# A change to a kernel

A Trainium2 kernel in raw Bass. Each change is traced through the code before it is run; then its result is given, and at the end why.

## The inputs

From the reference program:

~~~python
D_MODEL = 1024
BATCH = 1
SEQ = 1024
DEPTH = 1
DEC_BATCH = 8
DEC_SEQ = 4
PAST_LEN = 256
PAGE_SIZE = 128
N_META = 16
ATT_WIDTH = D_MODEL // 2
POOL_WIDTH = D_MODEL - ATT_WIDTH
N_ATT_HEADS = 4
HEAD_DIM = ATT_WIDTH // N_ATT_HEADS
QK_DIM = HEAD_DIM // 2
ROPE_DIM = QK_DIM // 4
ROPE_THETA = 500000.0
POOL_WINDOWS = (2, 4, 8, 16)
N_POOL_GROUPS = len(POOL_WINDOWS)
POOL_GROUP_DIM = POOL_WIDTH // N_POOL_GROUPS
POOL_STATE = max(POOL_WINDOWS) - 1
IN_WIDTH = 3 * ATT_WIDTH + POOL_WIDTH
N_KEYS = 128
N_EXPERTS = N_KEYS * N_KEYS
PEER_HEADS = 8
PEER_QDIM = 256
PEER_HALF = PEER_QDIM // 2
PEER_TOPK = 16
PEER_BLOCK = 128
Q_BLOCK = 128
EPS = 1e-6
NEG = -1e30
kernel_name = 'hymba_diffattn_pool_peer_step'
_drawn_inputs = setup_inputs
def setup_inputs(seed: int = 0) -> dict:
    key = jax.random.key(seed)
    ks = jax.random.split(key, 26)
    f32 = jnp.float32
    n_pages = PAST_LEN // PAGE_SIZE
    n_pool = (DEC_BATCH * n_pages * 5) // 4
    nrm = lambda k, s, sc: jax.random.normal(k, s, f32) * sc
    gain = lambda k, s: 1.0 + 0.05 * jax.random.normal(k, s, f32)
    perm = jax.random.permutation(ks[5], n_pool)[:DEC_BATCH * n_pages]
    return {
        'x_prompt': nrm(ks[0], (BATCH, SEQ, D_MODEL), 1.0),
        'x_sample': nrm(ks[1], (DEC_BATCH, DEC_SEQ, D_MODEL), 1.0),
        'cache_k': nrm(ks[2], (DEPTH, n_pool, PAGE_SIZE, N_ATT_HEADS, 2 * QK_DIM), 1.0),
        'cache_v': nrm(ks[3], (DEPTH, n_pool, PAGE_SIZE, N_ATT_HEADS, HEAD_DIM), 1.0),
        'state_pool': nrm(ks[4], (DEPTH, DEC_BATCH, POOL_STATE, POOL_WIDTH), 1.0),
        'page_table': perm.reshape(DEC_BATCH, n_pages).astype(jnp.int32),
        'meta_tokens': nrm(ks[6], (N_META, D_MODEL), 1.0),
        'norm1_g': gain(ks[7], (DEPTH, D_MODEL)),
        'w_in': nrm(ks[8], (DEPTH, D_MODEL, IN_WIDTH), D_MODEL ** -0.5),
        'q_norm_g': gain(ks[9], (DEPTH, QK_DIM)),
        'k_norm_g': gain(ks[10], (DEPTH, QK_DIM)),
        'lambda_q1': nrm(ks[11], (DEPTH, QK_DIM), 0.1),
        'lambda_k1': nrm(ks[12], (DEPTH, QK_DIM), 0.1),
        'lambda_q2': nrm(ks[13], (DEPTH, QK_DIM), 0.1),
        'lambda_k2': nrm(ks[14], (DEPTH, QK_DIM), 0.1),
        'subln_g': gain(ks[15], (DEPTH, HEAD_DIM)),
        'w_pool': nrm(ks[16], (DEPTH, N_POOL_GROUPS, POOL_GROUP_DIM, POOL_GROUP_DIM), POOL_GROUP_DIM ** -0.5),
        'b_pool': nrm(ks[17], (DEPTH, N_POOL_GROUPS, POOL_GROUP_DIM), 0.02),
        'pool_scale': gain(ks[18], (DEPTH, POOL_WIDTH)),
        'w_out': nrm(ks[19], (DEPTH, D_MODEL, D_MODEL), D_MODEL ** -0.5),
        'norm2_g': gain(ks[20], (DEPTH, D_MODEL)),
        'w_query': nrm(ks[21], (DEPTH, D_MODEL, PEER_HEADS * PEER_QDIM), D_MODEL ** -0.5),
        'sub_keys': nrm(ks[22], (DEPTH, PEER_HEADS, 2, N_KEYS, PEER_HALF), PEER_HALF ** -0.5),
        'w_u': nrm(ks[23], (DEPTH, N_EXPERTS, D_MODEL), D_MODEL ** -0.5),
        'w_v': nrm(ks[24], (DEPTH, N_EXPERTS, D_MODEL), 0.3),
    }
def setup_inputs(seed=0):
    import zlib
    import numpy as np
    out = dict(_drawn_inputs(seed))
    spreads = {}
    factors = {'b_pool': 3.407}
    for name, (base, spread) in spreads.items():
        noise = np.random.default_rng([zlib.crc32(name.encode()), seed]).standard_normal(out[name].shape)
        drawn = base * np.exp(spread * noise) if base else spread * noise
        out[name] = __import__('jax').numpy.asarray(drawn.astype(out[name].dtype))
    for name, factor in factors.items():
        out[name] = (out[name] * factor).astype(out[name].dtype)
    return out
~~~

## The kernel

This version passes the check below. Parts that the changes do not touch are left out, as marked.

~~~python
import math
from contextlib import ExitStack
import concourse.bass as bass
from concourse import mybir
import numpy as np
F32 = mybir.dt.float32
BF16 = mybir.dt.bfloat16
I32 = mybir.dt.int32
U32 = mybir.dt.uint32
ALU = mybir.AluOpType
ACT = mybir.ActivationFunctionType
AX = mybir.AxisListType
P = 128
# ... lines 14 to 16 left out
HEADS = 4
QK = 64
ROPE = QK // 4
# ... lines 20 to 23 left out
SEQS = 8
NEW = 4
PAST = 256
PAGE = 128
PAGES = PAST // PAGE
TILES = 9
LAST = TILES - 1
TAIL = META + SEQ - LAST * P
ROWS8 = TAIL + SEQS * NEW
KEYS = LAST * P
KTW = KEYS + ROWS8
# ... lines 35 to 39 left out
GROUPS = 2 * PH
# ... lines 41 to 44 left out
LAM_INIT = 0.8 - 0.6 * math.exp(-0.3 * 0)
SLOTS = 5
GRP = 4
SW = PAST + ROWS8
FOLD = 64
ROWSF = FOLD + ROWS8
TOPU = 10
_SHORT = -PICKS % SLOTS
# ... lines 53 to 66 stand in the diff
    flip_x1 = (x1 + 1, x1 + 2)
    r2 = x1 + 2
    route = x1 + 3
    take = (route + DC, route + 2 * DC, route + 3 * DC, route + 4 * DC)
# ... lines 71 to 76 stand in the diff
class Counter:
    def __init__(self, eng):
        self.eng, self.count = eng, {}
    def __call__(self, sem, more=1):
# ... lines 81 to 83 left out
        for sem, n in self.count.items():
            self.eng.sem_inc(sem, -n)
        self.count = {}
def build(nc, x, xT, g1T, w_in, gqk, cs, mt, mst, state, w_pool, b_poolT, scaleT, wqT, skT, g2T, g2b, lams,
          rows01, w_out, subT, mask, mext, msam, ktc, vc, pages, wuv, iota,
          y_all, k_all, v_all, p_last, state_old):
    with ExitStack() as ctx:
# ... lines 91 to 94 left out
        def sem(name):
            return ctx.enter_context(nc.semaphore(name))
# ... lines 97 to 100 left out
        KT = sb("KT", HEADS * KTW)
# ... lines 102 to 108 left out
        ext = sb("ext", 2 * ROWS8 + P)
        emask = sb("emask", ROWS8)
        ident = sb("ident", P)
        fold_id = sb("fold_id", ROWS8)
# ... lines 113 to 117 left out
        dots = sb("dots", SLOTS)
        gel = sb("gel", SLOTS)
# ... lines 120 to 127 left out
        att = maskw
        w_route = big2[:, :].rearrange("p (c n) -> p c n", c=DC)
        KT3 = KT[:, :].rearrange("p (h n) -> p h n", h=HEADS)
# ... lines 131 to 148 left out
        e0, e1, aT, x1n = (work[:, a:a + 1024] for a in (0, 1024, 2048, 3072))
        scores = work[:, 0:2048].rearrange("p (g n) -> p g n", g=GROUPS)
# ... lines 151 to 153 left out
        qT = qpw[:, 0:512].rearrange("p (h n) -> p h n", h=HEADS)
# ... lines 155 to 162 left out
        ex0, ex1, exT = ext[:, 0:ROWS8], ext[:, ROWS8:2 * ROWS8], ext[:, 2 * ROWS8:]
# ... lines 164 to 188 left out
        Y = pb("Y", 1024)
        S0 = pb("S0", 1024)
        S1 = pb("S1", 1024)
        T = pb("T", 512)
        O = pb("O", 512)
        S = [S0, S1]
# ... lines 195 to 199 left out
        pe_own, act_own, dve_own, pool_own = sem("pe_own"), sem("act_own"), sem("dve_own"), sem("pool_own")
        c_w_in = [sem(f"c_w_in{c}") for c in range(DC)]
        c_act = sem("c_act")
        c_dve = sem("c_dve")
# ... lines 204 to 242 left out
        x1n_free = sem("x1n_free")
        mask_in = sem("mask_in")
# ... lines 245 to 247 left out
        s_ready = sem("s_ready")
        nm_ready, exp_ready = sem("nm_ready"), sem("exp_ready")
        a_ready, a_used = sem("a_ready"), sem("a_used")
        t_free, t_ready = sem("t_free"), sem("t_ready")
# ... lines 252 to 272 left out
        dot_ready = sem("dot_ready")
        diag_ready = sem("diag_ready")
        y_ready = sem("y_ready")
        y_free = sem("y_free")
# ... lines 277 to 283 stand in the diff
        @block.sync
        def _(sp):
            n = Counter(sp)
# ... lines 287 to 306 left out
            for c in range(DC):
                sp.dma_start(w_in_sb[:, c, :], w_in[c]).then_inc(c_w_in[c], 16)
                if c == 1:
                    sp.dma_start(hgqk, gqk).then_inc(c_dve, 16)
                    sp.dma_start(bpT, b_poolT).then_inc(c_dve, 16)
                    sp.dma_start(scT, scaleT).then_inc(c_dve, 16)
# ... lines 313 to 318 stand in the diff
                    sp.dma_start(hwp, w_pool).then_inc(c_pe, 16)
                    sp.dma_start(hst[0:SEQS * STATE, :], state).then_inc(c_pe, 16)
                    sp.dma_start(hmst[0:SEQS * STATE, :], mst).then_inc(c_pe, 16)
# ... lines 322 to 327 left out
            with sp.Fori(0, LAST // 2) as j:
# ... lines 329 to 333 left out
            head_store(LAST, 0)
# ... lines 335 to 338 left out
            sp.wait_ge(folded, n(folded))
            sp.dma_start(w_out_sb, w_out.rearrange("(c p) n -> p c n", p=P)).then_inc(wo_in, 16)
            def a_load(t):
# ... lines 342 to 349 stand in the diff
                for g in range(SEQS // GRP):
                    sp.dma_start(msam_sb[g], msam[g]).then_inc(sam_in, 16)
                sp.dma_start(sam_q.rearrange("p h n -> p (h n)"), qp_dram[LAST][:, 0:512]).then_inc(sam_in, 16)
                for i in range(2 * SEQS):
                    g, what, b = i // (2 * GRP), (ktc, vc)[i // GRP % 2], i % GRP
                    sp.wait_ge(kv_free, n(kv_free))
                    for j in range(PAGES):
                        at = (GRP * g + b) * PAGES + j
                        page = sp.value_load(pt[0:1, at:at + 1], min_val=0, max_val=ktc.shape[0] - 1)
# ... lines 359 to 363 left out
            def y_out(t):
                r = tile_rows(t)
                sp.wait_ge(y_store, n(y_store))
                sp.dma_start(y_all[t][0:r, :], (aT if r == P else e0)[0:r, :]).then_inc(stored, 16)
# ... lines 368 to 380 stand in the diff
            y_out(LAST)
        @block.gpsimd
        def _(pool):
            n = Counter(pool)
            pool.memset(ident[:, :], 0.0).then_inc(pool_own, 1)
            pool.memset(hp[1], 0.0).then_inc(p0_ready, 1)
            pool.wait_ge(pool_own, n(pool_own))
            pool.affine_select(out=ident[:, :], in_=ident[:, :], compare_op=ALU.not_equal, fill=1.0,
# ... lines 389 to 392 left out
            for base in (0, -FOLD):
                pool.affine_select(out=fold_id[:, :], in_=fold_id[:, :], compare_op=ALU.not_equal, fill=1.0,
                                   base=base, pattern=[[-1, ROWS8]], channel_multiplier=1).then_inc(pool_own, 1)
# ... lines 396 to 400 left out
            def head(par):
                pool.wait_ge(xT_in[par], n(xT_in[par], 16))
                v = hxT[par].rearrange("p (c n) -> p c n", c=DC)
                pool.tensor_tensor(v, v, hg1.unsqueeze(2).to_broadcast([P, DC, P]), ALU.mult).then_inc(pool_own, 1)
                pool.wait_ge(pool_own, n(pool_own))
                pool.sem_inc(xg_ready, 1)
            with pool.Fori(0, LAST // 2):
                head(0)
                head(1)
                n.settle()
            head(0)
            pool.sem_inc(head_over, 1)
            n.settle()
            def gather(r, steps):
                for k in range(steps):
# ... lines 416 to 419 left out
                    pool.wait_ge(slot_free[SLOT[k]], n(slot_free[SLOT[k]]))
                    pool.indirect_dma_start(ring[SLOT[k]][0:r, :], None, wuv,
                                            bass.IndirectOffsetOnAxis(ap=idx_c[0:r, k:k + 1], axis=0)
                                            ).then_inc(landed[SLOT[k]], 16)
                n.settle()
            with pool.Fori(0, LAST):
# ... lines 426 to 428 left out
        def _(pe):
            n = Counter(pe)
            def head(par, first=False, last=False):
                pe.wait_ge(xg_ready, n(xg_ready))
                for q in range(4):
                    pe.wait_ge(z_free, n(z_free))
                    for c in range(DC):
                        if first and q == 0:
                            pe.wait_ge(c_w_in[c], n(c_w_in[c], 16))
                        mm = pe.matmul(zbank[q], hxT[par][:, c * P:(c + 1) * P],
                                       w_in_sb[:, c, q * 512:(q + 1) * 512], start=(c == 0), stop=(c == DC - 1))
                    mm.then_inc(z_ready, 1)
                pe.wait_ge(qk_ready, n(qk_ready))
                pe.wait_ge(qTp_free, n(qTp_free))
                for h in range(HEADS):
                    mm = pe.transpose(qTp[:, h * P:(h + 1) * P], hqk[par][:, h * P:(h + 1) * P], ident[:, :])
                mm.then_inc(qTp_ready, 1)
                pe.wait_ge(kTp_free, n(kTp_free))
                for h in range(HEADS):
                    mm = pe.transpose(kTp[:, h * P:(h + 1) * P], hqk[par][:, 512 + h * P:512 + (h + 1) * P], ident[:, :])
                mm.then_inc(kTp_ready, 1)
                pe.wait_ge(p_ready, n(p_ready))
                pe.wait_ge(mt_in[par], n(mt_in[par], 16))
                for g in range(4):
                    s = slice(g * P, (g + 1) * P)
                    pe.matmul(dTp[:, s], hp[par][:, s], hmt[par][:, s], start=True, stop=False)
                    mm = pe.matmul(dTp[:, s], hp[1 - par][:, s], hmt[par][:, 512 + g * P:512 + (g + 1) * P],
                                   start=False, stop=not last)
                    if last:
                        r = SEQS * STATE
                        mm = pe.matmul(dTp[:, s], hst[0:r, s], hmst[0:r, s], start=False, stop=True)
                mm.then_inc(dTp_ready, 1)
                pe.wait_ge(dT_ready, n(dT_ready))
                pe.wait_ge(py_free, n(py_free))
                for g in range(4):
                    s = slice(g * P, (g + 1) * P)
                    mm = pe.matmul(pyp[:, s], hwp[:, s], hdT[:, s], start=True, stop=True)
                mm.then_inc(py_ready, 1)
                pe.wait_ge(pe_done, n(pe_done))
                pe.sem_inc(in_free, 1)
# ... lines 469 to 471 left out
            head(0, first=True)
            head(1)
            n.settle()
            with pe.Fori(1, LAST // 2):
                head(0)
                head(1)
                n.settle()
            head(0, last=True)
# ... lines 480 to 482 left out
            for j in range(GROUPS):
# ... lines 484 to 486 left out
                bank = S[j % 2]
                for c in range(DC):
                    mm = pe.matmul(bank[:, c * P:(c + 1) * P], wqT_sb[:, j, c * P:(c + 1) * P], skT_sb[:, j, :],
                                   start=True, stop=True)
                mm.then_inc(fold_ready, 1)
# ... lines 492 to 495 left out
            def scores_of(h, u, last):
                c, m = divmod(u, 2)
                r = slice(QK * c, QK * c + QK)
                if h == 0 and u == 0:
                    pe.wait_ge(qp_in, n(qp_in, 16))
                if u == 0:
                    pe.wait_ge(s_free, n(s_free))
                    if last:
                        pe.wait_ge(t_free, n(t_free))
                mm = pe.matmul(S[c][:, m * 512:(m + 1) * 512], qT[r, h, :], KT3[r, h, m * 512:(m + 1) * 512],
                               start=True, stop=True)
                if last and m == 1:
                    mm = pe.matmul(T[:, c * ROWS8:(c + 1) * ROWS8], qT[r, h, :], KT3[r, h, KEYS:KTW],
                                   start=True, stop=True)
                    if c == 0:
                        mm.then_inc(pe_own, 1)
                        pe.wait_ge(pe_own, n(pe_own))
                if m == 1 and last and c == 1:
                    mm.then_inc(s_ready, 2)
# ... lines 515 to 520 stand in the diff
                for i in range(4):
# ... lines 522 to 530 stand in the diff
                    pe.sem_inc(a_used, 1)
                    if h == 0:
                        pe.wait_ge(o_free, n(o_free))
                for b in (2 * u, 2 * u + 1):
                    mm = pe.matmul(O[:, h * P:(h + 1) * P], aT[:, b * P:(b + 1) * P], V3[:, b, h * P:(h + 1) * P],
                                   start=(b == 0), stop=(b == LAST - 1) and not last, skip_group_check=True)
                if u == 3 and last:
                    mm = pe.matmul(O[:, h * P:(h + 1) * P], exT[0:ROWS8, :], V3[0:ROWS8, LAST, h * P:(h + 1) * P],
                                   start=False, stop=True, skip_group_check=True)
                if u == 3 and h == HEADS - 1:
                    mm.then_inc(o_ready, 1)
            def sample_scores(b):
# ... lines 543 to 545 left out
                for h in range(HEADS):
                    lo = P + P * h - (bl * 32 + h * 8)
                    w = QZ[:, lo:lo + P]
                    a, z = (bl == 0 and h == 0), (bl == GRP - 1 and h == HEADS - 1)
                    for i in range(PAGES):
                        pe.matmul(sam_s[:, i * P:(i + 1) * P], w, sam_kv[b % 2][:, (i * HEADS + h) * P:(i * HEADS + h + 1) * P],
                                  start=a and i == 0, stop=z, skip_group_check=True)
                    mm = pe.matmul(sam_s[:, PAST:SW], w, KT3[:, h, KEYS:KTW], start=False, stop=z,
                                   skip_group_check=True)
                mm.then_inc(qz_free, 1)
            def sample_flip():
                pe.wait_ge(sam_a, n(sam_a))
                pe.wait_ge(t_free, n(t_free))
                pe.transpose(T[:, 0:P], Ps[:, 0:P], ident[:, :])
                pe.transpose(T[:, P:2 * P], Ps[:, P:2 * P], ident[:, :])
                pe.transpose(T[0:ROWS8, 2 * P:3 * P], Ps[:, 2 * P:SW], ident[:, :]).then_inc(t_ready, 1)
            def sample_values(b):
                pe.wait_ge(qz_ready, n(qz_ready))
                pe.wait_ge(kv_in[b % 2], n(kv_in[b % 2], 32))
                for h in range(HEADS):
                    z = b == SEQS - 1
                    for i in range(PAGES + 1):
                        lo = P + P * (HEADS * i + h) - (TAIL + NEW * b)
                        if i < PAGES:
                            w, v = AZ[:, lo:lo + P], sam_kv[b % 2][:, i * 512 + h * P:i * 512 + (h + 1) * P]
                        else:
                            w, v = AZ[0:ROWS8, lo:lo + P], V3[0:ROWS8, LAST, h * P:(h + 1) * P]
                        mm = pe.matmul(sam_y[:, h * P:(h + 1) * P], w, v, start=(b == 0 and h == 0 and i == 0),
                                       stop=z and i == PAGES, skip_group_check=True)
                mm.then_inc(qz_free, 1)
            def flip_att():
                pe.wait_ge(att_ready, n(att_ready))
                pe.wait_ge(t_free, n(t_free))
                for h in range(HEADS):
                    mm = pe.transpose(T[:, h * P:(h + 1) * P], att[:, h * P:(h + 1) * P], ident[:, :])
                mm.then_inc(t_ready, 1)
            def project(u):
# ... lines 583 to 586 left out
                lhs = aT[:, c * P:(c + 1) * P] if c < HEADS else pyT[:, c - HEADS, :]
                mm = pe.matmul(S0[:, m * 512:(m + 1) * 512], lhs, w_out_sb[:, c, m * 512:(m + 1) * 512],
                               start=(c == 0), stop=(c == DC - 1), skip_group_check=True)
                if u == 2 * DC - 1:
                    mm.then_inc(proj_ready, 1)
            def flip_x1(m):
                if m == 0:
                    pe.wait_ge(x1_ready, n(x1_ready))
                pe.wait_ge(t_free, n(t_free))
                for i in range(4):
                    b = 4 * m + i
                    mm = pe.transpose(T[:, i * P:(i + 1) * P], x1n[:, b * P:(b + 1) * P], ident[:, :])
                mm.then_inc(t_ready, 1)
            def route(u):
# ... lines 601 to 604 left out
                mm = pe.matmul(route_bank[q], aT[:, c * P:(c + 1) * P], w_route[:, c, q * 512:(q + 1) * 512],
                               start=(c == 0), stop=(c == DC - 1), skip_group_check=True)
                if c == DC - 1:
                    mm.then_inc(route_ready, 1)
            def a_part(k, last=False, samples=False):
                at = Plan
                for h in range(HEADS):
                    for u in at.head(k, at.scores, h):
                        scores_of(h, u, last)
                    for m in at.head(k, at.flip, h):
                        flip(m, last)
                    for u in at.head(k, at.values, h):
                        values(h, u, last)
                if samples:
                    for g in range(SEQS // GRP):
                        s = at.sample0 + at.samplew * g
# ... lines 621 to 627 left out
                if k == at.flip_att:
                    flip_att()
                if at.project <= k < at.project + 2 * DC:
                    project(k - at.project)
                for m in range(2):
                    if k == at.flip_x1[m]:
                        flip_x1(m)
# ... lines 635 to 655 stand in the diff
            with pe.Fori(0, LAST - 1):
                for k in range(PICKS):
                    g_step(k, P, PICKS)
# ... lines 659 to 666 left out
        def _(act):
# ... lines 668 to 670 left out
            act.sem_inc(t_free, 1)
# ... lines 672 to 674 left out
            def head(par, t):
                act.wait_ge(x_in[par], n(x_in[par], 16))
                act.activation(hx[par], hx[par], ACT.Square, accum_out=ss1).then_inc(act_own, 1)
                act.wait_ge(act_own, n(act_own))
                act.activation(rs1, ss1, ACT.Sqrt, scale=1.0 / D, bias=eps).then_inc(sq_ready, 1)
                act.wait_ge(r1_ready, n(r1_ready))
                act.wait_ge(qk_free, n(qk_free))
                for q in range(4):
                    act.wait_ge(z_ready, n(z_ready))
                    dst = [hqk[par][:, 0:512], hqk[par][:, 512:1024], V3[:, t, :], hp[par]][q]
                    act.activation(dst, zbank[q], ACT.Copy, scale=rs1).then_inc(act_own, 1)
                    act.wait_ge(act_own, n(act_own))
                    act.sem_inc(z_free, 1)
                    if q == 1:
                        act.sem_inc(qk_raw, 1)
                    if q == 2:
                        act.wait_ge(ss16_ready, n(ss16_ready))
                        act.activation(rs16, ss16, ACT.Sqrt, scale=1.0 / QK, bias=eps).then_inc(rs16_ready, 1)
                act.sem_inc(p_ready, 1)
                act.sem_inc(v_store, 1)
                act.wait_ge(qTp_ready, n(qTp_ready))
                act.activation(hqp[par][:, 0:512], qTp, ACT.Copy).then_inc(act_own, 1)
                act.wait_ge(act_own, n(act_own))
                act.sem_inc(qTp_free, 1)
                act.sem_inc(qp_store, 1)
                act.wait_ge(dTp_ready, n(dTp_ready))
                act.activation(hdT, dTp, ACT.Copy).then_inc(dT_ready, 1)
            with act.Fori(0, LAST // 2) as j:
                head(0, 2 * j)
                head(1, 2 * j + 1)
                n.settle()
            head(0, LAST)
# ... lines 707 to 712 left out
            def exps(c, last):
                act.wait_ge(nm_ready, n(nm_ready))
                act.activation([e0, e1][c], [e0, e1][c], ACT.Exp, scale=-1.0, bias=nm[:, c:c + 1],
                               accum_out=sums[:, c:c + 1]).then_inc(act_own, 1)
                if last:
                    act.activation([ex0, ex1][c], [ex0, ex1][c], ACT.Exp, scale=-1.0, bias=nm[:, c:c + 1],
                                   accum_out=sums[:, 2 + c:3 + c]).then_inc(act_own, 1)
                act.wait_ge(act_own, n(act_own, 2 if last else 1))
                if c == 1:
                    act.sem_inc(exp_ready, 1)
            def evac(dst, src):
                act.wait_ge(t_ready, n(t_ready))
                act.activation(dst, src, ACT.Copy).then_inc(act_own, 1)
                act.wait_ge(act_own, n(act_own))
                act.sem_inc(t_free, 1)
                act.sem_inc(t_evac, 1)
            def a_part(k, last=False, samples=False):
                at = Plan
# ... lines 731 to 741 stand in the diff
                        s = at.sample0 + at.samplew * g
                        if k == s + 9:
                            act.wait_ge(sam_min, n(sam_min))
                            act.activation(Ps, Ps, ACT.Exp, scale=-1.0, bias=snm, accum_out=ssum).then_inc(sam_exp, 1)
                        if k == s + 10:
                            act.wait_ge(t_ready, n(t_ready))
                            act.activation(PT[:, 0:2, :], T[:, 0:2 * P].rearrange("p (k n) -> p k n", k=2),
                                           ACT.Copy).then_inc(act_own, 1)
                            act.activation(PT[0:ROWS8, 2, :], T[0:ROWS8, 2 * P:3 * P], ACT.Copy).then_inc(act_own, 1)
                            act.wait_ge(act_own, n(act_own, 2))
                            act.sem_inc(t_free, 1)
                            act.sem_inc(pt_ready, 1)
                if k == at.att:
                    act.wait_ge(o_ready, n(o_ready))
                    act.activation(att[:, :], O[:, :], ACT.Copy).then_inc(act_own, 1)
                    act.wait_ge(act_own, n(act_own))
                    act.sem_inc(o_free, 1)
                    act.sem_inc(att_raw, 1)
# ... lines 760 to 775 stand in the diff
                            act.wait_ge(r2_ready, n(r2_ready))
                        act.wait_ge(route_ready, n(route_ready))
                        act.activation(work[:, q * 512:(q + 1) * 512], route_bank[q], ACT.Copy, scale=r2)\
                            .then_inc(act_own, 1)
                        act.wait_ge(act_own, n(act_own))
# ... lines 781 to 783 left out
                if k == at.gate + 1:
                    act.wait_ge(gexp_in, n(gexp_in))
                    act.activation(gate_n[:, :], gate_n[:, :], ACT.Exp).then_inc(gexp_out, 1)
# ... lines 787 to 792 stand in the diff
                    act.wait_ge(act_own, n(act_own))
                    if r < P:
# ... lines 795 to 803 stand in the diff
                act.activation(diag[0:r, s * P:s * P + w], (ident if r == P else fold_id)[0:r, 0:w], ACT.Copy,
                               scale=amp[0:r, s:s + 1]).then_inc(diag_ready, 1)
            for k in range(PICKS):
                a_part(k, samples=True)
            n.settle()
            with act.Fori(0, LAST - 1):
# ... lines 810 to 819 left out
        def _(dve):
# ... lines 821 to 828 left out
            dve.sem_inc(fold_free, 2)
            dve.sem_inc(s_free, 1)
            dve.sem_inc(kv_free, 2)
# ... lines 832 to 838 stand in the diff
                                         op0=ALU.mult, op1=ALU.add, accum_out=lamt[:, i:i + 1]).then_inc(dve_own, 1)
                dve.wait_ge(dve_own, n(dve_own))
            dve.sem_inc(lam_ready, 1)
            n.settle()
            def head(par, t):
                dve.wait_ge(sq_ready, n(sq_ready))
                dve.reciprocal(rs1, rs1).then_inc(r1_ready, 1)
                dve.wait_ge(qk_raw, n(qk_raw))
                qk = hqk[par]
                qk3 = qk.rearrange("p (g n) -> p g n", g=16)
                dve.tensor_tensor(hsq, qk, qk, ALU.mult).then_inc(dve_own, 1)
                dve.wait_ge(dve_own, n(dve_own))
                dve.tensor_reduce(ss16, hsq.rearrange("p (g n) -> p g n", g=16), AX.X, ALU.add).then_inc(ss16_ready, 1)
                dve.wait_ge(rs16_ready, n(rs16_ready))
                dve.reciprocal(rs16, rs16).then_inc(dve_own, 1)
                dve.wait_ge(dve_own, n(dve_own))
                dve.tensor_tensor(qk3, qk3, rs16.unsqueeze(2).to_broadcast([P, 16, QK]), ALU.mult)\
                    .then_inc(dve_own, 1)
                dve.wait_ge(dve_own, n(dve_own))
                dve.tensor_tensor(qk, qk, hgqk, ALU.mult).then_inc(dve_own, 1)
                dve.wait_ge(dve_own, n(dve_own))
                dve.wait_ge(cs_in[par], n(cs_in[par], 16))
                a, b = qk3[:, :, 0:HALF], qk3[:, :, HALF:ROPE]
                cos = hcs[par][:, 0:HALF].unsqueeze(1).to_broadcast([P, 16, HALF])
                sin = hcs[par][:, HALF:ROPE].unsqueeze(1).to_broadcast([P, 16, HALF])
                tmp = [hrope[:, i * 128:(i + 1) * 128].rearrange("p (g n) -> p g n", g=16) for i in range(4)]
                for to, u, w in zip(tmp, (a, b, b, a), (cos, sin, cos, sin)):
                    dve.tensor_tensor(to, u, w, ALU.mult).then_inc(dve_own, 1)
                dve.wait_ge(dve_own, n(dve_own, 4))
                dve.tensor_tensor(a, tmp[0], tmp[1], ALU.subtract).then_inc(dve_own, 1)
                dve.tensor_tensor(b, tmp[2], tmp[3], ALU.add).then_inc(dve_own, 1)
                dve.wait_ge(dve_own, n(dve_own, 2))
                dve.sem_inc(qk_ready, 1)
                dve.sem_inc(k_store, 1)
                dve.wait_ge(kTp_ready, n(kTp_ready))
                w = P if not isinstance(t, int) or t < LAST else ROWS8
                dve.tensor_copy(KT3[:, :, bass.ds(t * P, w)],
                                kTp.rearrange("p (h n) -> p h n", h=HEADS)[:, :, 0:w]).then_inc(dve_own, 1)
                dve.wait_ge(dve_own, n(dve_own))
                dve.sem_inc(kTp_free, 1)
                dve.wait_ge(py_ready, n(py_ready))
                for g in range(4):
                    dve.tensor_scalar(hqp[par][:, 512 + g * P:512 + (g + 1) * P], pyp[:, g * P:(g + 1) * P],
                                      bpT[:, g:g + 1], scT[:, g:g + 1], ALU.add, ALU.mult).then_inc(dve_own, 1)
                dve.wait_ge(dve_own, n(dve_own, 4))
                dve.sem_inc(py_free, 1)
                dve.sem_inc(pe_done, 1)
                dve.sem_inc(qp_store, 1)
            with dve.Fori(0, LAST // 2) as j:
                head(0, 2 * j)
                head(1, 2 * j + 1)
                n.settle()
            head(0, LAST)
            dve.wait_ge(head_over, n(head_over, 4))
            for j in range(GROUPS):
                dve.wait_ge(fold_ready, n(fold_ready))
                dve.tensor_tensor(w_route[:, :, j * P:(j + 1) * P],
                                  S[j % 2][:, :].rearrange("p (c n) -> p c n", c=DC),
# ... lines 897 to 912 left out
            for c in range(HEADS):
                dve.tensor_scalar(w_out_sb[:, c, :], w_out_sb[:, c, :], subc, 1.0 - LAM_INIT, ALU.mult, ALU.mult)\
                    .then_inc(dve_own, 1)
            dve.wait_ge(dve_own, n(dve_own, HEADS))
            dve.sem_inc(wo_ready, 1)
            n.settle()
# ... lines 919 to 925 stand in the diff
                low = nmx if last else nm
                dve.tensor_tensor_reduce(out=[e0, e1][c], in0=S[c][:, :], in1=mask_sb, scale=-(QK ** -0.5),
                                         scalar=3e38, op0=ALU.add, op1=ALU.min,
                                         accum_out=low[:, c:c + 1]).then_inc(dve_own, 1)
                if last:
                    dve.tensor_tensor_reduce(out=[ex0, ex1][c], in0=T[:, c * ROWS8:(c + 1) * ROWS8], in1=emask[:, :],
                                             scale=-(QK ** -0.5), scalar=3e38, op0=ALU.add, op1=ALU.min,
# ... lines 933 to 937 left out
                if c == 1:
                    dve.sem_inc(s_free, 1)
                    if last:
                        dve.sem_inc(t_free, 1)
            def combine(part, last):
# ... lines 943 to 955 left out
                else:
                    dve.scalar_tensor_tensor(e0, e0, rc[:, 0:1], e1, ALU.mult, ALU.add).then_inc(dve_own, 1)
                    if last:
                        dve.scalar_tensor_tensor(ex0, ex0, rc[:, 0:1], ex1, ALU.mult, ALU.add).then_inc(dve_own, 1)
                    dve.wait_ge(dve_own, n(dve_own, 2 if last else 1))
                    dve.sem_inc(a_ready, 1)
            def sample(k, g, s):
                for i in range(GRP):
                    b = GRP * g + i
                    if k == s + 2 * i:
# ... lines 966 to 973 left out
                        for c in range(2):
                            r = slice(QK * c, QK * c + QK)
                            dve.tensor_copy(QZ[r, P:].rearrange("p (h n) -> p h n", h=HEADS)[:, :, c * NEW:(c + 1) * NEW],
# ... lines 977 to 979 left out
                if k == s + 8:
                    dve.wait_ge(qz_free, n(qz_free))
                    dve.sem_inc(kv_free, 1)
                    dve.tensor_tensor_reduce(out=Ps, in0=sam_s, in1=msam_sb[g], scale=-(QK ** -0.5), scalar=3e38,
# ... lines 984 to 1021 left out
            def top16(values, indices, source, which, lo):
                m = len(which)
                for g in which:
                    dve.max(values[:, g, lo:lo + 8], source[:, g, :]).then_inc(dve_own, 1)
# ... lines 1026 to 1086 left out
            def a_part(k, last=False, samples=False):
                at = Plan
                for h in range(HEADS):
                    for c in at.head(k, at.scale, h):
                        scale_mask(h, c, last)
                    for part in at.head(k, at.combine, h):
                        combine(part, last)
                        if last and h == HEADS - 1 and part == 1:
                            dve.sem_inc(add_free, 1)
                if samples:
                    for g in range(SEQS // GRP):
                        sample(k, g, at.sample0 + at.samplew * g)
                    if k == at.sample_out:
                        sample_out()
                if k == at.squares:
                    dve.wait_ge(a_used, n(a_used))
                    dve.wait_ge(att_raw, n(att_raw))
                    if last:
                        dve.wait_ge(add_in, n(add_in, 16))
                        dve.tensor_tensor(att[:, :], att[:, :], add_o, ALU.add).then_inc(dve_own, 1)
                        dve.wait_ge(dve_own, n(dve_own))
                    dve.tensor_tensor(e1[:, 0:ATT], att[:, :], att[:, :], ALU.mult).then_inc(dve_own, 1)
                    dve.wait_ge(dve_own, n(dve_own))
                    dve.tensor_reduce(ss4, e1[:, 0:ATT].rearrange("p (h n) -> p h n", h=HEADS), AX.X, ALU.add)\
                        .then_inc(ss4_ready, 1)
                if k == at.norm:
# ... lines 1113 to 1115 left out
                    a3 = att[:, :].rearrange("p (h n) -> p h n", h=HEADS)
                    dve.tensor_tensor(a3, a3, rs4.unsqueeze(2).to_broadcast([P, HEADS, P]), ALU.mult)\
                        .then_inc(att_ready, 1)
                if k == at.x1:
                    dve.wait_ge(x1_in, n(x1_in, 16))
                    dve.wait_ge(proj_ready, n(proj_ready))
                    dve.tensor_tensor(x1n, x1n, S0[:, :], ALU.add).then_inc(dve_own, 1)
# ... lines 1123 to 1126 left out
                if k == at.r2:
# ... lines 1128 to 1131 left out
                if at.top <= k < at.top + 4 * TOPU:
                    top_part(*divmod(k - at.top, TOPU))
                g3 = gate_n[:, :].rearrange("p (h k) -> p h k", h=PH)
                if k == at.gate:
# ... lines 1136 to 1139 left out
                if k == at.gate + 2:
# ... lines 1141 to 1149 left out
            def promote_lo(last=False):
                half = slice(0, PICKS // 2)
                dve.tensor_copy(idx_c[:, half], idx_n[:, half]).then_inc(dve_own, 1)
                dve.wait_ge(dve_own, n(dve_own))
                if last:
                    dve.tensor_copy(idx_c[FOLD:ROWSF, half], idx_n[0:ROWS8, PICKS // 2:]).then_inc(dve_own, 1)
                    dve.wait_ge(dve_own, n(dve_own))
                dve.sem_inc(idx_lo, 1)
            def promote(last=False):
# ... lines 1159 to 1162 left out
                dve.scalar_tensor_tensor(h2c[:, :], x1n, r2, g2w[:, :], ALU.mult, ALU.mult).then_inc(dve_own, 1)
                dve.wait_ge(dve_own, n(dve_own))
                if last:
# ... lines 1166 to 1172 stand in the diff
                dot = dve.tensor_tensor_reduce(out=ring[s][0:r, 0:D], in0=ring[s][0:r, 0:D], in1=h2c[0:r, :],
                                               scale=1.0, scalar=0.0, op0=ALU.mult, op1=ALU.add,
                                               accum_out=dots[0:r, s:s + 1])
                if k < PICKS - 1:
                    dot.then_inc(dot_ready, 1)
                else:
                    dot.then_inc(dve_own, 1)
                    dve.wait_ge(dve_own, n(dve_own))
                    dve.sem_inc(dot_ready, 1)
            def finish(r, last_slot):
                dve.wait_ge(y_ready, n(y_ready))
                dve.sem_inc(slot_free[last_slot], 1)
                dve.tensor_copy((aT if r == P else e0)[0:r, :], Y[0:r, :]).then_inc(dve_own, 1)
                dve.wait_ge(dve_own, n(dve_own))
                dve.sem_inc(y_free, 1)
                dve.sem_inc(y_store, 1)
# ... lines 1189 to 1195 stand in the diff
                    if k == Plan.promote:
                        promote_lo(last)
            def turn(t, last):
                promote(last)
                for k in range(EARLY):
                    g_step(t, k, ROWSF if last else P)
                finish(P, SLOT[PICKS - 1])
# ... lines 1203 to 1206 left out
            for k in range(EARLY):
                g_step(0, k, P)
            n.settle()
            with dve.Fori(0, LAST - 1) as t:
# ... lines 1211 to 1213 left out
            g_rest(LAST - 1, True)
            turn(LAST, True)
            for k in range(EARLY, PICKS // 2):
                g_step(LAST, k, ROWSF)
            finish(ROWS8, SLOT[PICKS // 2 - 1])
def rotary_table():
    pos = np.zeros(TILES * P)
    pos[:META + SEQ] = np.arange(META + SEQ)
    pos[META + SEQ:LAST * P + ROWS8] = PAST + np.arange(SEQS * NEW) % NEW
# ... lines 1223 to 1225 left out
def pool_tables():
    cur = np.zeros((TILES, P, 2, 4, P), np.float32)
    old = np.zeros((SEQS, STATE, 4, P), np.float32)
    for g, w in enumerate(WINDOWS):
        for t in range(TILES):
            for p in range(P if t < LAST else TAIL):
# ... lines 1232 to 1235 left out
        for b in range(SEQS):
            for s in range(NEW):
                p = TAIL + NEW * b + s
                for q in range(s - w + 1, s + 1):
                    if q >= 0:
                        cur[LAST, TAIL + NEW * b + q, 0, g, p] += 1.0 / w
                    else:
                        old[b, STATE + q, g, p] += 1.0 / w
                cur[LAST, p, 0, g, p] -= 1
    return cur.reshape(TILES, P, 1024), old.reshape(SEQS * STATE, 512)
def masks(bf16):
    full = np.full((TILES, P, KEYS), NEG, np.float32)
# ... lines 1248 to 1250 left out
    extra = np.full((P, ROWS8), NEG, np.float32)
# ... lines 1252 to 1261 left out
def kernel(x_prompt, x_sample, cache_k, cache_v, state_pool, page_table, meta_tokens, norm1_g, w_in,
# ... lines 1263 to 1281 left out
    mask, mext, msam = masks(ml_dtypes.bfloat16)
# ... lines 1283 to 1328 left out
~~~

## The check

Each version is built for the chip and then run in the instruction-level simulator with its race detector on. The run must end, and the outputs must be finite and agree with the reference within bounds. A version can fail by a data race, a semaphore race, a deadlock, NaN or inf, wrong values, a read of memory that it has not written, or a refusal by the build. The simulator fills memory that was never written with NaN and refuses most reads of bytes that still belong to an earlier tile.

## Change 1, to the kernel above

~~~diff
--- before.py
+++ after.py
@@ -53,14 +53,14 @@
 _LONG = (PICKS - _SHORT * (SLOTS - 1)) // SLOTS
 SLOT = [s for i in range(_LONG + _SHORT) for s in range(SLOTS - 1 if 10 <= i < 10 + _SHORT else SLOTS)]
 USE = [SLOT[:k + 1].count(SLOT[k]) for k in range(PICKS)]
-EARLY = 2
+EARLY = 1
 class Plan:
     head0, headw = 1, 9
-    scores, scale, exp = (0, 1, 2, 3), (3, 4), (3, 5)
-    combine, flip, values = (6, 7), (8, 9), (10, 11, 12, 13)
+    scores, scale, exp = (0, 1, 2, 3), (3, 4), (5, 5)
+    combine, flip, evac, values = (7, 8), (9, 10, 11), (10, 11, 11), (11, 12, 13, 14)
     sample0, samplew = 1, 20
     sample_out = sample0 + samplew * SEQS // GRP
-    att = head0 + HEADS * headw + 5
+    att = head0 + HEADS * headw + 6
     squares, norm, flip_att = att + 1, att + 3, att + 4
     project = flip_att + 1
     x1 = project + 2 * DC
@@ -71,6 +71,7 @@
     top = take[0] + 1
     gate = top + 4 * TOPU
     promote = PICKS - 10
+    residual, x1n_free = 16, 24
     @classmethod
     def head(cls, k, at, h):
         return [i for i, a in enumerate(at) if k == cls.head0 + cls.headw * h + a]
@@ -277,7 +278,7 @@
         y_store = sem("y_store")
         y_stored = sem("y_stored")
         x1n_read = sem("x1n_read")
-        h2_ready, gate_ready = sem("h2_ready"), sem("gate_ready")
+        gate_ready = sem("gate_ready")
         block = ctx.enter_context(nc.Block())
         def tile_rows(t):
             return P if not isinstance(t, int) or t < LAST else ROWS8
@@ -313,6 +314,7 @@
                     sp.dma_start(g2c, g2T).then_inc(c_dve, 16)
                     sp.dma_start(subc, subT).then_inc(c_dve, 16)
                     sp.dma_start(r01, rows01).then_inc(c_dve, 16)
+                    sp.dma_start(emask[:, :], mext).then_inc(c_dve, 16)
                     sp.dma_start(att[:, 0:256], lams).then_inc(c_dve, 16)
                     sp.dma_start(g2w[:, :], g2b).then_inc(c_dve, 16)
                     sp.dma_start(iota16[:, :], iota).then_inc(c_dve, 16)
@@ -342,8 +344,7 @@
                 sp.wait_ge(a_over, n(a_over))
                 sp.dma_start(mask_sb, mask[t]).then_inc(mask_in, 16)
                 sp.dma_start(qpw[:, :], qp_dram[t]).then_inc(qp_in, 16)
-                if isinstance(t, int) and t == LAST:
-                    sp.dma_start(emask[:, :], mext).then_inc(mask_in, 16)
+            def x_load(t):
                 sp.wait_ge(x1n_free, n(x1n_free))
                 sp.dma_start(x1n, x[t]).then_inc(x1_in, 16)
             def sample_load():
@@ -368,13 +369,16 @@
                 sp.wait_ge(stored, n(stored, 16))
                 sp.sem_inc(y_stored, 1)
             a_load(0)
+            x_load(0)
             sample_load()
+            a_load(1)
             n.settle()
             with sp.Fori(0, LAST - 1) as t:
-                a_load(t + 1)
+                x_load(t + 1)
+                a_load(t + 2)
                 y_out(t)
                 n.settle()
-            a_load(LAST)
+            x_load(LAST)
             sp.wait_ge(add_free, n(add_free))
             sp.dma_start(add_o, sam_dram).then_inc(add_in, 16)
             y_out(LAST - 1)
@@ -515,6 +519,11 @@
                 if m == 1 and not last:
                     mm.then_inc(s_ready, 1)
             def flip(m, last):
+                if m == 2:
+                    if last:
+                        pe.wait_ge(t_free, n(t_free))
+                        pe.transpose(T[0:ROWS8, 0:P], ex0, ident[:, :]).then_inc(t_ready, 1)
+                    return
                 if m == 0:
                     pe.wait_ge(a_ready, n(a_ready))
                 pe.wait_ge(t_free, n(t_free))
@@ -522,9 +531,6 @@
                     b = 4 * m + i
                     mm = pe.transpose(T[:, i * P:(i + 1) * P], e0[:, b * P:(b + 1) * P], ident[:, :])
                 mm.then_inc(t_ready, 1)
-                if m == 1 and last:
-                    pe.wait_ge(t_free, n(t_free))
-                    pe.transpose(T[0:ROWS8, 0:P], ex0, ident[:, :]).then_inc(t_ready, 1)
             def values(h, u, last):
                 if u == 0:
                     pe.wait_ge(t_evac, n(t_evac, 3 if last else 2))
@@ -635,21 +641,21 @@
                 if at.route <= k < at.route + 4 * DC:
                     route(k - at.route)
             def g_step(k, r, steps):
+                s = SLOT[k]
+                w = P if r == P else ROWS8
                 if k == 0:
                     pe.wait_ge(y_free, n(y_free))
-                    pe.wait_ge(h2_ready, n(h2_ready))
-                    for m in range(2):
-                        mm = pe.matmul(Y[:, m * 512:(m + 1) * 512], ident[:, :], x1n[:, m * 512:(m + 1) * 512],
-                                       start=True, stop=False, skip_group_check=True)
-                    mm.then_inc(x1n_read, 1)
                 pe.wait_ge(diag_ready, n(diag_ready))
-                s = SLOT[k]
-                w = P if r == P else ROWS8
                 for m in range(2):
                     mm = pe.matmul(Y[0:w, m * 512:(m + 1) * 512], diag[0:r, s * P:s * P + w],
                                    ring[s][0:r, D + m * 512:D + (m + 1) * 512],
-                                   start=False, stop=(k == steps - 1), skip_group_check=True)
+                                   start=(k == 0), stop=(k == steps - 1), skip_group_check=True)
                 mm.then_inc(slot_free[s] if k < steps - 1 else y_ready, 1)
+                if k == Plan.residual:
+                    for m in range(2):
+                        mm = pe.matmul(Y[0:w, m * 512:(m + 1) * 512], ident[:, 0:w], x1n[:, m * 512:(m + 1) * 512],
+                                       start=False, stop=False, skip_group_check=True)
+                    mm.then_inc(x1n_read, 1)
             for k in range(PICKS):
                 a_part(k, samples=True)
             n.settle()
@@ -731,11 +737,12 @@
                 for h in range(HEADS):
                     for c in at.head(k, at.exp, h):
                         exps(c, last)
-                    for m in at.head(k, at.flip, h):
+                    for m in at.head(k, at.evac, h):
                         if h == 0 and m == 0:
                             act.wait_ge(y_stored, n(y_stored))
-                        evac(aT[:, m * 512:(m + 1) * 512], T[:, :])
-                        if last and m == 1:
+                        if m < 2:
+                            evac(aT[:, m * 512:(m + 1) * 512], T[:, :])
+                        elif last:
                             evac(exT[0:ROWS8, :], T[0:ROWS8, 0:P])
                 if samples:
                     for g in range(SEQS // GRP):
@@ -760,16 +767,16 @@
                 if k == at.squares + 1:
                     act.wait_ge(ss4_ready, n(ss4_ready))
                     act.activation(rs4, ss4, ACT.Sqrt, scale=1.0 / P, bias=eps).then_inc(rs4_ready, 1)
-                if k == at.flip_att:
+                if k == at.flip_att + 1:
                     evac(aT[:, 0:512], T[:, :])
                 if k == at.flip_x1[0]:
                     act.wait_ge(x1_sq, n(x1_sq))
                     act.activation(e0, x1n, ACT.Square, accum_out=ss2).then_inc(act_own, 1)
                     act.wait_ge(act_own, n(act_own))
                     act.activation(rs2, ss2, ACT.Sqrt, scale=1.0 / D, bias=eps).then_inc(rs2_ready, 1)
-                    evac(aT[:, 0:512], T[:, :])
-                if k == at.flip_x1[1]:
-                    evac(aT[:, 512:1024], T[:, :])
+                for m in range(2):
+                    if k == at.flip_x1[m] + 1:
+                        evac(aT[:, m * 512:(m + 1) * 512], T[:, :])
                 for q in range(4):
                     if k == at.take[q]:
                         if q == 0:
@@ -787,6 +794,9 @@
             def g_step(k, r):
                 s = SLOT[k]
                 w = P if r == P else ROWS8
+                act.wait_ge(dot_ready, n(dot_ready))
+                act.activation(gel[0:r, s:s + 1], dots[0:r, s:s + 1], ACT.Gelu).then_inc(act_own, 1)
+                act.wait_ge(act_own, n(act_own))
                 if k == 0:
                     act.wait_ge(gate_ready, n(gate_ready))
                     act.activation(gate_c[:, :], gate_n[:, :], ACT.Copy).then_inc(act_own, 1)
@@ -795,9 +805,6 @@
                         act.activation(gate_c[FOLD:ROWSF, 0:PICKS // 2], gate_n[0:ROWS8, PICKS // 2:], ACT.Copy)\
                             .then_inc(act_own, 1)
                         act.wait_ge(act_own, n(act_own))
-                act.wait_ge(dot_ready, n(dot_ready))
-                act.activation(gel[0:r, s:s + 1], dots[0:r, s:s + 1], ACT.Gelu).then_inc(act_own, 1)
-                act.wait_ge(act_own, n(act_own))
                 act.activation(amp[0:r, s:s + 1], gel[0:r, s:s + 1], ACT.Copy, scale=gate_c[0:r, k:k + 1])\
                     .then_inc(act_own, 1)
                 act.wait_ge(act_own, n(act_own))
@@ -832,7 +839,7 @@
             dve.sem_inc(y_stored, 2)
             dve.sem_inc(x1n_free, 1)
             dve.sem_inc(a_over, 1)
-            dve.wait_ge(c_dve, n(c_dve, 9 * 16))
+            dve.wait_ge(c_dve, n(c_dve, 10 * 16))
             for i in range(2):
                 dve.tensor_tensor_reduce(out=att[:, i * 128:i * 128 + QK], in0=att[:, i * 128:i * 128 + QK],
                                          in1=att[:, i * 128 + QK:(i + 1) * 128], scale=1.0, scalar=0.0,
@@ -919,7 +926,7 @@
             def scale_mask(h, c, last):
                 if c == 0:
                     if h == 0:
-                        dve.wait_ge(mask_in, n(mask_in, 32 if last else 16))
+                        dve.wait_ge(mask_in, n(mask_in, 16))
                     else:
                         dve.wait_ge(a_used, n(a_used))
                 dve.wait_ge(s_ready, n(s_ready))
@@ -1166,7 +1173,6 @@
                     dve.tensor_copy(h2c[FOLD:ROWSF, :], h2c[0:ROWS8, :]).then_inc(dve_own, 1)
                     dve.wait_ge(dve_own, n(dve_own))
                 dve.sem_inc(gate_ready, 1)
-                dve.sem_inc(h2_ready, 1)
             def g_step(t, k, r):
                 s = SLOT[k]
                 dve.wait_ge(landed[s], t * (16 * SLOT.count(s)) + 16 * USE[k])
@@ -1189,7 +1195,7 @@
             def g_rest(t, last):
                 for k in range(EARLY, PICKS):
                     g_step(t, k, P)
-                    if k == EARLY:
+                    if k == Plan.x1n_free:
                         dve.wait_ge(x1n_read, n(x1n_read))
                         dve.sem_inc(x1n_free, 1)
                     a_part(k, last)
~~~

### Trace

1. Hunks in diff order.
 - Constants: `EARLY` goes from 2 to 1. In `Plan`, `exp`, `combine`, `flip`, the new `evac`, `values` and `att` get new offsets; `residual, x1n_free = 16, 24` is added.
 - Semaphores: `h2_ready` removed.
 - SP: `emask` is loaded on `c_dve` instead of `mask_in`; `a_load` is split into `a_load` and `x_load`; mask/qp prefetch runs one tile further ahead.
 - PE: `flip` gets m == 2 for the `ex0` transpose into T; the `x1n` residual into Y moves from k == 0 to k == 16, and `start=(k == 0)` goes on the diag matmul.
 - ACT: evacuations follow `at.evac` and the `+ 1` steps; Gelu moves ahead of the gate copy.
 - DVE: `c_dve` count 10*16, `mask_in` 16, `x1n_free` at k == 24.

2. `emask`: old count 9*16 is gqk, bpT, scT, g2c, subc, r01, lams, g2w, iota. One more DMA makes 10*16, which the changed wait asks for. `scale_mask` now waits 16 on `mask_in` in every tile, matching one mask DMA per `a_load`. Under its own name `emask` is written before the DVE passes `c_dve`. Closes.

3. SP loads: LAST = 8. `a_load` runs for 0, 1, then t+2 for t = 0..6, so 2..8: nine calls, as before. `x_load` runs for 0, 1..7, 8. Does `a_load(t + 2)` ahead of `y_out(t)` form a cycle? `a_load(2)` waits for the attention of tile 1 to be over. That attention waits on `y_stored` for its second count, met by the initial `dve.sem_inc(y_stored, 2)`. Tile 2 needs `y_out(0)`, issued after `a_load(2)`. No cycle. The place where `a_over` is raised is left out; in the earlier code the mask and qp loads of `a_load(1)` already rested on that semaphore alone.

4. Y accumulation: Y has 1024 fp32, two banks, one per m. At k = 0 both halves carry `start=True`, clearing bits over the quadrants written and overwriting. At k = 16 the identity matmul has start False on the same `Y[0:w]`, so it adds. By the Trainium skill's page on PSUM, a matmul without `first_mm` adds where the bit is set, and k = 0 set those bits. In the last tile w = 48, steps = 64, and `finish` copies only 48 rows. Values agree.

5. Does `x1n` get overwritten before the residual read? `x1n_read` is raised on the residual's last matmul at k = 16; the DVE waits for it at k = 24, then raises `x1n_free`; `x_load` waits for that. The removed `h2_ready` is replaced by `diag_ready`, whose ACT chain at k = 0 waits `gate_ready`, raised in `promote`, after `x1n` is complete. At k = 24 the DVE waits for PE work that needs, of the dots, only those through 16. Closed.

6. ACT `g_step`: Gelu of slot k now precedes `gate_ready` at k = 0. The dot of k = 0 follows `promote` on the DVE, so `gate_ready` is already raised. `gate_c` is written and read on ACT, with the `act_own` wait between. `EARLY = 1` puts one dot before `finish`; `y_free` still comes after the Y copy. No fault.

7. Ordinary heads: base k = 1 + 9h. At offsets 9 and 10 the PE runs `flip(0)` and `flip(1)`; ACT evacuates at 10 and 11; `values` starts at 11 and waits `t_evac` 2. When `last` is False, `scores_of` does not touch T or `t_free`, so T alternates flip, evac, flip, evac. At offset 10 `flip(1)` waits for evac 0 of the same offset on another engine. ACT's step 10 needs only the DVE dot, PE steps already done and, in head 0, `y_stored`. These tiles go through. `att` at 1 + 36 + 6 = 43 follows the final `values` at 1 + 27 + 14 = 42.

8. Same steps with `last` True, counting `t_free` tokens. T is one bank with one token: initially `act.sem_inc(t_free, 1)`. Takers on the PE are `scores_of` at u == 0 (`if last: pe.wait_ge(t_free, n(t_free))`), each `flip` m, `flip_att`, `flip_x1` and the sample flip. Givers are `evac`, the sample copy, and `scale_mask` with c == 1 (`if last: dve.sem_inc(t_free, 1)`).
 - k = 1: head 0, u = 0 takes the token. k = 4: u = 3 raises `s_ready`. k = 5: DVE c = 1 gives the token back.
 - k = 10: head 0 offset 9, `flip(0)` takes the token. In the same k, head 1 has offset 0: the PE loop goes on to `scores_of(1, 0, True)`, which needs a token. ACT reaches `evac` m = 0 at offset 10, k = 11, and gives one. ACT's `g_step(11)` ahead of that needs only DVE dot 11 and slots freed by earlier PE steps, so it proceeds. The PE's head 1 scores take this token.
 - k = 11: head 0 offset 10, `flip(1, True)` waits `t_free`.

9. Who can give that token? `evac` m = 1 on ACT waits `t_ready`, raised only by the blocked `flip(1)`. `scale_mask` of head 1 with c = 1 waits `s_ready`, raised with `if m == 1 and last and c == 1` at u = 3, which the PE issues at k = 13, behind `flip(1)` in its own program. So neither giver can act.

10. Could a spare token exist? Every taker printed has exactly one giver, and the initial token is one, so T ends each tile with one. The earlier offsets were `flip` (8, 9) with the `ex0` transpose inside `m == 1`: head 0 issued every flip by offset 9 before head 1's u = 0 in the same k. The new offsets 9, 10, 11 put head 1's claim on T between `flip(0)` and `flip(1)`. No schedule avoids this, because both are on the PE in program order.

11. Remaining places: `flip_att` with evac one step later, and `flip_x1` with evac at x1 + 2 and x1 + 3, alternate take and give with no scores between them. They close.

12. Weighing: tiles 0 to 7 attention is expected to run without fault on the printed lines. In the last tile's attention, run during the expert steps of tile 7, the PE should stop at k = 11 on `t_free`, ACT on `t_ready` and the DVE on `a_used`. That is certain on every schedule; nothing printed points to an earlier race. The forecast is a hang.

Verdict before the run: it deadlocks (chance of passing: 4 in 100).

### Result

The version deadlocked.

~~~text
DeadlockException: Deadlock detected!
simulate(): machine quiescent with 22 timeline(s) still parked — deadlock:
  Core 0: PE waits for ACT, ACT waits for PE.
  The program has branches, so an instruction said to be still to come may never run.
  Core 0: PE is stuck at I-3181 (Matmult, kernel.py:532): t_free (Sem179) is 3 and must be >= 4. ACT I-5211 (EventSemaphore, just before kernel.py:731) would add 1, but comes 1 instruction after I-5209, where ACT is stuck; 16 more instructions would add to it; PE I-3117 (EventSemaphore) has lowered it.
  Core 0: ACT is stuck at I-5209 (Activation, kernel.py:731): t_ready (Sem180) is 1 and must be >= 2. PE I-3184 (Matmult, kernel.py:532) would add 1, but comes 3 instructions after I-3181, where PE 
~~~

## Trying a fix

Steps 8 and 9 found this: the PE's `t_free` 3 against 4 is head 0's `flip(1)`, and ACT's `t_ready` 1 against 2 is its second `evac`. Head 1 must claim T only after head 0's third evacuation, so the claim and both T matmuls move to u == 3.

~~~diff
--- before.py
+++ after.py
@@ -59,5 +59,5 @@
     scores, scale, exp = (0, 1, 2, 3), (3, 4), (5, 5)
     combine, flip, evac, values = (7, 8), (9, 10, 11), (10, 11, 11), (11, 12, 13, 14)
-    sample0, samplew = 1, 20
+    sample0, samplew = 2, 20
     sample_out = sample0 + samplew * SEQS // GRP
     att = head0 + HEADS * headw + 6
@@ -505,14 +505,15 @@
                 if u == 0:
                     pe.wait_ge(s_free, n(s_free))
-                    if last:
-                        pe.wait_ge(t_free, n(t_free))
                 mm = pe.matmul(S[c][:, m * 512:(m + 1) * 512], qT[r, h, :], KT3[r, h, m * 512:(m + 1) * 512],
                                start=True, stop=True)
-                if last and m == 1:
-                    mm = pe.matmul(T[:, c * ROWS8:(c + 1) * ROWS8], qT[r, h, :], KT3[r, h, KEYS:KTW],
-                                   start=True, stop=True)
-                    if c == 0:
-                        mm.then_inc(pe_own, 1)
-                        pe.wait_ge(pe_own, n(pe_own))
+                if last and u == 3:
+                    pe.wait_ge(t_free, n(t_free))
+                    for i in range(2):
+                        r = slice(QK * i, QK * i + QK)
+                        mm = pe.matmul(T[:, i * ROWS8:(i + 1) * ROWS8], qT[r, h, :], KT3[r, h, KEYS:KTW],
+                                       start=True, stop=True)
+                        if i == 0:
+                            mm.then_inc(pe_own, 1)
+                            pe.wait_ge(pe_own, n(pe_own))
                 if m == 1 and last and c == 1:
                     mm.then_inc(s_ready, 2)
~~~

Flips end at offset 11, the next head's offset 2, before its claim at 3; `s_ready` already rose only at u == 3, and the row tiles stay separated by `pe_own`. In tile 0 ACT's sample copy at k = 11 precedes `evac` 1 at 12; if the left-out sample flip stands at s + 10, likely, it would take the wrong T. `sample0` 2 orders both. Left-out sample lines that suit only 1 remain the risk. Chance of passing: 72 in 100.

The patched version passed the check.

The run confirms that head 0's flips now finish before head 1 claims T, with no fault left that this check finds; the patched version was not run on a chip. The patch cures the deadlock and gives up the early claim on T. `sample0` at 2 starts each sample group and `sample_out` one step later; it rests on a guess at where the left-out `sample_flip` is issued, and no run tested it alone.

## Why change 1 failed

The rule: a claim on a one-token buffer may not stand, in one engine's program order, ahead of another taker when its own release waits for work behind that taker. It follows from `t_free` holding one token for T and from each engine running its program in order.

Before the change `flip = (8, 9)` with `headw` 9 put all of head 0's flips, the `ex0` transpose included, ahead of head 1's claim. The waits are real semaphore waits, so by the code a chip would hang too; not run.

The trace in hindsight. Steps 8 to 10 decided it, and they hold. Step 7 is false for tile 0: "T alternates flip, evac, flip, evac". With samples, ACT's order on T is `evac` 0 at k = 11, the sample copy at `s + 10` = 11, then `evac` 1 at k = 12. Where PE issues `sample_flip` is left out; if it follows `flip(1)` at k = 11, the copy takes `flip(1)`'s `t_ready` and PT gets the wrong block. Whether that altered values is not shown: the first run stopped on the deadlock, and the patched version had already moved the samples by one step. Step 8's "ACT's g_step(11) ahead of that" rests on a left-out loop; the message shows ACT past `evac` 0. Step 12's "tiles 0 to 7 attention is expected to run without fault" rests on the same oversight for tile 0.

To carry over. When pipeline offsets move, list every taker of a shared one-token buffer per step, across adjacent heads and in the last-tile and sample branches, and check that no claim stands ahead of another taker on the same engine while the work that the claim's release waits for comes behind that taker. Check too that the engine that empties the buffer does so in the order in which it is filled.
